# A change to a kernel

A Trainium2 kernel in raw Bass. Each change is traced through the code before it is run; then its result is given, and at the end why.

## The inputs

From the reference program:

~~~python
D_MODEL = 2048
BATCH = 1
SEQ = 256
DEPTH = 2
D_MIX = D_MODEL
EPS = 1e-6
SWA_HEAD_DIM = 64
SWA_HEADS = D_MIX // 2 // SWA_HEAD_DIM
SWA_KV_HEADS = 4
SWA_GROUP = SWA_HEADS // SWA_KV_HEADS
SWA_WIDTH = SWA_HEADS * SWA_HEAD_DIM
SWA_KV_WIDTH = SWA_KV_HEADS * SWA_HEAD_DIM
WINDOW = 128
ROT_DIM = SWA_HEAD_DIM // 4
ROPE_THETA = 500000.0
SG_WIDTH = D_MIX // 4
SG_GROUPS = 8
SG_GROUP_DIM = SG_WIDTH // SG_GROUPS
SG_CHUNK = 128
GLA_HEADS = 4
GLA_WIDTH = D_MIX // 4
GLA_DV = GLA_WIDTH // GLA_HEADS
GLA_DK = GLA_DV // 2
GLA_KEY_WIDTH = GLA_HEADS * GLA_DK
GLA_GATE_RANK = 16
GLA_GATE_TAU = 16.0
GLA_CHUNK = 64
IN_SIZES = (SWA_WIDTH, SWA_KV_WIDTH, SWA_KV_WIDTH,
            SG_WIDTH, SG_WIDTH,
            GLA_KEY_WIDTH, GLA_KEY_WIDTH, GLA_WIDTH,
            GLA_GATE_RANK,
            D_MIX)
IN_PROJ_WIDTH = SWA_WIDTH + 2 * SWA_KV_WIDTH + 2 * SG_WIDTH + 2 * GLA_KEY_WIDTH + GLA_WIDTH + GLA_GATE_RANK + D_MIX
CHUNK = 64
Q_BLOCK = 128
HA = 8
HB = 4
def setup_inputs(seed=0):
    out = dict(first_inputs(seed))
    for name, value in second_inputs(seed + 1).items():
        if name != "x":
            out[name + "_2"] = value
    return out
def setup_inputs(seed=0):
    import zlib
    import numpy as np
    out = dict(_drawn_inputs(seed))
    spreads = {}
    factors = {'swa_sinks': 7.861,
     'sg_ln_g': 6.328,
     'sg_ln_b': 8.0,
     'gla_b_gate': 3.141,
     'gla_norm_g': 2.973,
     'attn_norm_2': 3.655,
     'q_a_norm_2': 8.0,
     'kv_a_norm_2': 8.0,
     'lambda_q1_2': 7.929,
     'lambda_q2_2': 3.064,
     'lambda_k2_2': 3.648,
     'diff_subln_2': 5.616,
     'rel_bias_2': 7.268,
     'final_norm_2': 2.797}
    for name, (base, spread) in spreads.items():
        noise = np.random.default_rng([zlib.crc32(name.encode()), seed]).standard_normal(out[name].shape)
        drawn = base * np.exp(spread * noise) if base else spread * noise
        out[name] = __import__('jax').numpy.asarray(drawn.astype(out[name].dtype))
    for name, factor in factors.items():
        out[name] = (out[name] * factor).astype(out[name].dtype)
    return out
~~~

## The kernel

This version passes the check below. Parts that the changes do not touch are left out, as marked.

~~~python
from contextlib import ExitStack
import itertools
import math
import numpy as np
import concourse.bass as bass
from concourse import mybir
F32 = mybir.dt.float32
F32R = mybir.dt.float32r
I32 = mybir.dt.int32
ACT = mybir.ActivationFunctionType
ALU = mybir.AluOpType
AX = mybir.AxisListType
P = 128
TOK = 2
D = 2048
KC = D // P
DEPTH = 2
EPS = 1e-6
BIG = 1e30
RAW_SLOTS = 10
# ... lines 21 to 26 stand in the diff
HD = 64
QH, KVH = 16, 4
C_Q, C_K, C_V, C_SU, C_SV, C_CQ, C_CK, C_CV, C_CG, C_Z = 0, 1024, 1280, 1536, 2048, 2560, 2816, 3072, 3584, 3600
# ... lines 30 to 32 left out
LEVELS = 7
# ... lines 34 to 87 left out
class Tally:
    def __init__(self):
        self.n = {}
    def __call__(self, sem, by=1):
        self.n[sem.name] = self.n.get(sem.name, 0) + by
        return self.n[sem.name]
    def so_far(self, sem):
        return self.n.get(sem.name, 0)
QUARTERS = 4
QC = KC // QUARTERS
# ... lines 98 to 123 left out
def group_major(w, k0, chunks, col0, ncols, width):
    per, tiles = per_group(width), ncols // width
    v = w[k0 * P:(k0 + chunks) * P, col0:col0 + ncols].reshape(chunks, P, tiles, width)
    return np.concatenate([v[k:k + per].transpose(2, 1, 0, 3).reshape(tiles, -1) for k in range(0, chunks, per)], axis=1)
def heads_apart(w, first):
    v = w.reshape(*w.shape[:2], HA, -1)
# ... lines 130 to 136 stand in the diff
        self.tiles = ncols // width
# ... lines 138 to 151 stand in the diff
    ctx = ExitStack()
    with ctx:
        cursor = [(nc.sbuf_base + 63) // 64 * 64]
        made = {}
        def at(name, shape, dt, offset):
            made[name] = nc.alloc_sbuf_tensor_at(name, shape, dt, offset=offset)
            return made[name]
# ... lines 159 to 164 left out
        class Area:
            def __init__(self, start):
                self.start = self.end = start
            def __call__(self, name, shape, dt=F32):
                t = at(name, shape, dt, self.end)
                self.end += (4 * words(shape) + 31) // 32 * 32
                return t
# ... lines 172 to 179 left out
        stat = sb("stat", [P, 64])
# ... lines 181 to 189 left out
        hT_at = cursor[0]
        hT_both = sb("hT_both", [P, KC, 2, 2 * P], F32R)
        hT_hi, hT_lo = hT_both[:, :, 0], hT_both[:, :, 1]
        raw = sb("raw", [P, RAW_SLOTS, GROUP])
        w_lo = at("w_lo", [P, RAW_SLOTS, GROUP], F32R, cursor[0] - 4 * RAW_SLOTS * GROUP)
        def blocks(ring, slot, cnt, width):
            return ring[:, slot, 0:cnt * width].rearrange("p (c n) -> p c n", n=width)
        w_hi = sb("w_hi", [P, SPLIT_SLOTS, GROUP], F32R)
        def hi_blocks(slot, cnt, width):
            pitch = (width + 3) // 4 * 4
            return blocks(w_hi, slot, cnt, pitch)[:, :, 0:width]
# ... lines 201 to 246 left out
        probs2 = A2("probs2", [P, 4, COLS])
# ... lines 248 to 264 left out
        dtmp = A2v("dtmp", [P, 2, P])
        A2m = Area(work_at)
# ... lines 267 to 273 stand in the diff
        assert A3.end <= hT_at + 2 * 4 * KC * 2 * P
        for area, end in ((A1, nc.sbuf_usable_end), (A2, nc.sbuf_usable_end), (A2m, nc.sbuf_usable_end),
                          (A1k, A1.end), (A2v, kv_at + 4 * 2 * HA * VA)):
            assert area.end <= end, (area.start, area.end, end)
        ps = ctx.enter_context(nc.psum_tensor("ps", [P, 8, COLS], F32))
        def sem(name):
            return ctx.enter_context(nc.semaphore(name))
        raw_landed = [sem(f"raw_landed{i}") for i in range(RAW_SLOTS)]
        class S:
# ... lines 283 to 290 left out
            hi_ready = sem("hi_ready")
            group_read = sem("group_read")
            group_multiplied = sem("group_multiplied")
            act_evacuated = sem("act_evacuated")
            dve_evacuated = sem("dve_evacuated")
            act_bank_filled = sem("act_bank_filled")
            act_bank_drained = sem("act_bank_drained")
# ... lines 298 to 300 left out
            dve_step = sem("dve_step")
            pool_step = sem("pool_step")
            lhs_hi = sem("lhs_hi")
# ... lines 304 to 323 left out
            u_ready = sem("u_ready")
            u_rounded = sem("u_rounded")
            u_split = sem("u_split")
            rstd_squared = sem("rstd_squared")
            lam_in = sem("lam_in")
            lam_exp = sem("lam_exp")
            tables = sem("tables")
            final_ready = sem("final_ready")
# ... lines 332 to 337 stand in the diff
            out_squared = sem("out_squared")
            out_scaled = sem("out_scaled")
# ... lines 340 to 347 left out
        jobs = {}
# ... lines 349 to 351 left out
        group_at = []
# ... lines 353 to 362 left out
        def plan(*parts, mods=()):
            steps = []
# ... lines 365 to 374 left out
            for step, (_, _, times) in enumerate(steps):
# ... lines 376 to 379 left out
                while loaded <= min(step + AHEAD, len(steps) - 1):
                    job, q, _ = steps[loaded]
# ... lines 382 to 398 left out
        def product(name, lhs, **how):
            _, _, _, chunks, col0, ncols, width = shapes[name]
            return Job(name, io[f"w_{name}"], chunks, ncols, width, lhs, col0=col0, **how)
        parts = [(product(f"in{'abcd'[q]}0", hT, lhs0=q * QC, evac="dve" if q else "act", pinned=True),
# ... lines 403 to 410 left out
        for l in range(DEPTH):
            parts += [(job, ()) for job in (
                product(f"c2{l}", hT), product(f"in2{l}", hT),
                product(f"uqn{l}", cT), product(f"uqr{l}", cT), product(f"ukn{l}", cT, lhs0=3),
                product(f"uv{l}", cT, lhs0=3), product(f"rest2{l}", hT),
# ... lines 416 to 422 stand in the diff
            for job in jobs_:
                for q, (i, j) in enumerate(job.steps()):
                    yield job, i, j, job.L + q
        lead_first, lead_at = {}, {}
        def lead(name, *steps, first=0, at=lead_at):
            for b, L in enumerate(steps):
                at.setdefault(L, []).append((jobs[name], first + b))
        def after(name, *steps):
            return [jobs[name].L + k for k in steps]
# ... lines 432 to 438 left out
        for l in range(DEPTH):
            lead(f"out{l}", *after(f"out{l}", -5, -4, -3, -2, -1, 0, 3, 4))
            lead(f"uqn{l}", *after(f"uqn{l}", -3, -2))
            lead(f"oa{l}", *after(f"oa{l}", -4, -3, -2, -1))
# ... lines 443 to 449 stand in the diff
        up_at = {job.L + job.steps().index((i, len(job.groups) - 1)) + (1 if job.paired and i == 0 else 2): (job, i)
# ... lines 451 to 462 stand in the diff
                next(steps)
        def finish(steps):
            for _ in steps:
# ... lines 466 to 468 left out
        class Walk:
            def __init__(self, *steps):
                self.steps, self.at = steps, 0
            def upto(self, L):
                while self.at < L:
                    for s_ in self.steps:
                        next(s_)
                    self.at += 1
# ... lines 477 to 481 left out
        def pinned(job, i):
            return job.pinned and i == job.turns
        def bank(job, i, t):
            if job.swept and i == 2 or pinned(job, i):
                return 4 + t
            return 2 * ((job.T + i) % 2) + t
# ... lines 488 to 491 left out
        class Mixer:
# ... lines 493 to 507 left out
            def joined(self, s):
# ... lines 509 to 521 left out
        def own(m, t, hs):
# ... lines 523 to 605 left out
        def _(sp):
# ... lines 607 to 624 left out
        def _(pool):
# ... lines 626 to 661 left out
            for l in range(DEPTH):
# ... lines 663 to 666 left out
                rsqrt(4, 4)
                pool.wait_ge(S.mla_done, l + 1)
                pool.dma_start(bias_c[:], io["rel"][l]).then_inc(S.rows_landed, 16)
# ... lines 670 to 676 stand in the diff
        @block.scalar
        def _(act):
            n = Tally()
# ... lines 680 to 693 stand in the diff
                if kind == "ina":
                    for t in range(TOK):
                        c = i * job.width
                        a = act.activation(proj[:, t, c:c + job.width], ps[:, bank(job, i, t), 0:job.width], ACT.Copy)
                    a.then_inc(S.act_evacuated, 1)
                    return
                if kind in ("in", "rest"):
                    c0, c1 = job.col0 + i * job.width, job.col0 + (i + 1) * job.width
                    pieces = [(max(c0, a), min(c1, b), g) for a, b, g in ((0, C_SU, False), (C_SU, C_CQ, True), (C_CQ, C_Z, False))
                              if max(c0, a) < min(c1, b)]
                    pieces = [(t, *piece) for t in range(TOK) for piece in pieces]
                    for k, (t, a, b, g) in enumerate(pieces):
                        ins = act.activation(proj[:, t, a:b], ps[:, bank(job, i, t), a - c0:b - c0],
                                             ACT.Gelu_apprx_tanh if g else ACT.Copy)
                        if k < len(pieces) - 1:
                            link(ins)
                    ins.then_inc(S.act_evacuated, 1)
                    return
                if kind in ("uqn", "ukn"):
                    b, dst = bank(job, i, 0), (qaT if kind == "uqn" else kaT)[:, 4 * i:4 * i + 4]
                    act.activation(dst.rearrange("p h n -> p (h n)"), ps[:, b:b + 2].rearrange("p b n -> p (b n)"), ACT.Copy
                                   ).then_inc(S.act_evacuated, 1)
                    return
                for t in range(TOK):
                    src = ps[:, bank(job, i, t), 0:job.width]
                    c = job.col0 + i * job.width
                    f, scale = ACT.Copy, 1.0
                    if kind == "z":
                        dst, f = proj[:, t, c:c + job.width], ACT.Silu
                    elif kind == "uqr":
                        dst = qr[:, t]
                    elif kind == "uv":
                        dst = kv[:, t, i * COLS:(i + 1) * COLS]
                    else:
                        if kind == "c2" and i == 0:
                            act.wait_ge(S.rstd_ready, rstd_value(l, 0))
                        dst, scale = proj2[:, t, c:c + job.width], stat[:, 8 + t:9 + t]
                    a = act.activation(dst, src, f, scale=scale)
                    a.then_inc(S.act_evacuated if t else S.act_step, 1)
                n(S.act_step)
            def split_bank(dst, b, scale=None, bias=None, layer=None):
# ... lines 735 to 744 left out
                else:
                    for c in range(2):
# ... lines 747 to 750 left out
                        a.then_inc(S.act_bank_drained if c else S.act_step, 1)
                    act.wait_ge(S.act_step, n(S.act_step))
                    act.wait_ge(S.act_bank_drained, n.so_far(S.act_bank_filled))
                act.activation(dst[:, 2 * b:2 * b + 2], hf[:, u % 2], ACT.Copy).then_inc(S.lhs_hi, 1)
            def copy_u(job, i):
                act.wait_ge(S.group_multiplied, tile_multiplied(job, i))
                if up_tiles(job, i) > 2:
                    act.wait_ge(S.u_split, up_tiles(job, i) - 2)
                b = bank(job, i, 0)
                act.activation(u[:, i % 2], ps[:, b:b + 2, 2 * P:4 * P], ACT.Copy).then_inc(S.u_copied, 1)
# ... lines 761 to 766 stand in the diff
            def square_sum(t, i, src, junk):
                act.activation(junk, src[:, t, i * COLS:(i + 1) * COLS], ACT.Square,
                               accum_out=stat[:, 16 + 4 * t + i:17 + 4 * t + i]).then_inc(S.squares_ready, 1)
                act.wait_ge(S.squares_ready, n(S.squares_ready))
            def squares_of(job, i, junk):
                act.wait_ge(S.dve_evacuated, job.E + i + 1)
                square_sums(i, x, junk)
            def tail(job, t):
                if job.kind == "out":
                    if t == 0:
                        act.wait_ge(S.out_scaled, job.layer + 1)
                    else:
                        act.wait_ge(S.group_multiplied, job.L + job.tiles * len(job.groups))
# ... lines 780 to 803 left out
            def split(job, b):
                l = job.layer
                if job.kind in ("ina", "inb", "inc", "ind", "in"):
                    split_bank(hT_hi, b, hcol, mod[:, l], l)
                elif job.kind == "c2":
                    split_bank(hT_hi, b, cols2[:, l, 0:KC])
                elif job.kind == "uqn":
                    split_bank(cT_hi, b, cols2[:, l, 32:36])
                elif job.kind == "up":
                    split_bank(hT_hi, b, cols2[:, l, KC:2 * KC])
                else:
                    split_bank(hT_hi, b)
            def wide():
                prev = None
                for job, i, j, L, splits in ahead(order):
                    if prev and prev[0].kind == "ina" and j == 1:
                        evacuate(*prev)
                        prev = None
# ... lines 822 to 842 left out
                    last = len(job.groups) - 1
                    if prev and (j == min(5 if job.kind == "c2" else 1, last) or job.swept):
                        evacuate(*prev)
                        prev = None
# ... lines 847 to 854 stand in the diff
            def bank_copy(dst, width=COLS, scale=1.0):
                parts_copy([(0, dst.shape[0], dst)], width, scale)
            def parts_copy(parts, width=COLS, scale=1.0):
                act.wait_ge(S.act_bank_filled, n(S.act_bank_filled))
# ... lines 859 to 864 left out
                a.then_inc(S.act_bank_drained, 1)
# ... lines 866 to 958 left out
            walk = Walk(wide())
# ... lines 960 to 980 left out
            for l in range(DEPTH):
                c2, oc_, up = (jobs[name] for name in (f"c2{l}", f"oc{l}", f"up{l}0"))
                walk.upto(c2.L + 2)
                if l == 0:
                    for i in range(D // COLS):
                        walk.upto(c2.L + 7 + i)
# ... lines 987 to 993 stand in the diff
                for j, (t, c0, c1) in enumerate(((0, C_CQ2, C_CKV), (1, C_CQ2, C_CKV), (0, C_CKV, C_KR), (1, C_CKV, C_KR))):
                    act.activation(kv[:, 0, 0:c1 - c0], proj2[:, t, c0:c1], ACT.Square, accum_out=stat[:, 4 + j:5 + j]
# ... lines 996 to 1005 left out
            act.wait_ge(S.rstd_ready, rstd_value(DEPTH, 1))
            act.activation(fx[:, 1, 0:FINAL], fx[:, 1, 0:FINAL], ACT.Copy, scale=stat[:, 9:10]).then_inc(S.late_ready, 1)
# ... lines 1008 to 1010 left out
        def _(dve):
            n = Tally()
# ... lines 1013 to 1024 stand in the diff
                return dve.scalar_tensor_tensor(out=x[:, t, k], in0=out_sb[:, t, k], scalar=stat[:, 8 + t:9 + t],
                                                in1=x[:, t, k], op0=ALU.mult, op1=ALU.add)
            def token_variance(t, parts=D // COLS):
                link(dve.tensor_reduce(stat[:, t:t + 1], stat[:, 16 + 4 * t:16 + 4 * t + parts], AX.X, ALU.add))
                variance([(t, t + 1, D)])
            def tail(job, t):
                i, l = job.tiles - 1, job.layer
                if t == 0:
                    dve.wait_ge(S.first_token, jobs_tailed.index(job.name) + 1)
                else:
                    dve.wait_ge(S.group_multiplied, job.L + job.tiles * len(job.groups))
# ... lines 1036 to 1067 left out
            def closing(job):
                i, last = job.tiles - 1, TOK * job.tiles
# ... lines 1070 to 1099 left out
            def down_sum(job, i, t):
                v = x[:, t, i * COLS:(i + 1) * COLS]
                dve.wait_ge(S.rstd_squared, job.layer + 1)
                return dve.scalar_tensor_tensor(out=v, in0=ps[:, bank(job, i, t)], scalar=stat[:, 56 + t:57 + t], in1=v,
                                                op0=ALU.mult, op1=ALU.add)
            def square_u(job, i):
                dve.wait_ge(S.u_copied, up_tiles(job, i))
                b, v = bank(job, i, 0), u[:, i % 2]
# ... lines 1108 to 1117 stand in the diff
                    dve.wait_ge(S.dve_evacuated, job.E + i)
                if job.kind == "out":
                    dve.wait_ge(S.gate_landed, 16 * (job.layer + 1))
                    dve.wait_ge(S.out_squared, TOK * (job.layer * job.tiles + i + 1))
                    for t in range(TOK):
                        a = scaled_sum(job, i, t)
                    a.then_inc(S.dve_evacuated, 1)
                    return
                if job.kind in ("inb", "inc", "ind"):
                    if job.kind == "inb":
                        dve.wait_ge(S.act_evacuated, jobs["ina0"].E + i + 1)
# ... lines 1129 to 1134 stand in the diff
                        a = down_sum(job, i, t)
                    else:
                        a = dve.tensor_tensor(v, v, ps[:, bank(job, i, t), 0:job.width], ALU.add)
                    if t == 0:
                        link(a)
                a.then_inc(S.dve_evacuated, 1)
# ... lines 1141 to 1147 left out
            def mod_product(l, block, part, G):
                dve.wait_ge(raw_landed[G % RAW_SLOTS], 16 * (G // RAW_SLOTS + 1))
# ... lines 1150 to 1156 left out
            def mod_pair(l, block, part, G):
# ... lines 1158 to 1163 left out
                if KC <= block < 2 * KC and block % QC == QC - 1:
                    dve.wait_ge(S.group_read, G + 2)
                    quarter_columns(l, (block - KC) // QC)
            def quarter_columns(l, q):
# ... lines 1168 to 1173 left out
                dve.scalar_tensor_tensor(out=hcol[:, k], in0=m[:, 1], scalar=1.0, in1=cols1[:, l, k],
                                         op0=ALU.add, op1=ALU.mult).then_inc(S.hcol_ready, 1)
            def y_part(l, k):
                at0, c, w = ((0, C_Q, 1024), (1024, C_SU, COLS), (1536, C_CV, COLS))[k]
                y = proj[:, :, C_Z + at0:C_Z + at0 + w]
                dve.wait_ge(S.act_evacuated, jobs[f"z{l}"].E + k + 2)
# ... lines 1180 to 1188 stand in the diff
                    for m in mods_at.get(L, ()):
                        mod_product(*m)
# ... lines 1191 to 1204 left out
                    last = len(job.groups) - 1
                    if prev and (j == (0 if prev[0].kind in ("ob", "oc") else min(2 if job.kind == "out" else 1, last)) or job.swept):
                        evacuate(*prev)
                        prev = None
                    if L - 2 in up_at:
                        split_u(*up_at[L - 2])
                    if L in up_at:
                        square_u(*up_at[L])
                    if j == last:
# ... lines 1214 to 1220 stand in the diff
                dve.wait_ge(S.rows_landed, 16 * (ROWS1 * DEPTH + ROWS2 * DEPTH + 1))
                dve.wait_ge(S.dve_evacuated, jobs["down11"].E + i + 1)
                k = slice(i * COLS, (i + 1) * COLS)
                return dve.tensor_tensor(fx[:, t, k], x[:, t, k], frow[:, k], ALU.mult)
            def split_bank(job, b):
# ... lines 1226 to 1228 left out
                dve.tensor_tensor(dst_lo[:, 2 * b:2 * b + 2], hf[:, u_ % 2],
                                  dst_hi[:, 2 * b:2 * b + 2].bitcast(F32), ALU.subtract).then_inc(S.lhs_ready, 1)
# ... lines 1231 to 1311 left out
            def join(g):
                t, hs = dif.groups[g]
                nh, r = len(hs), g % 4
                first, second = dif.e(g), dif.e(g + 1)
# ... lines 1316 to 1569 left out
            walk = Walk(wide())
            for l in range(DEPTH):
# ... lines 1572 to 1581 left out
                dve.wait_ge(S.group_read, mod_at[l, 3 * KC - 1, 1] + 1)
# ... lines 1583 to 1586 left out
                if l:
                    walk.upto(jobs["c20"].L + 1)
                    update_tiles(l, (2, 3))
                dve.wait_ge(S.x_ready, 4 * (l + 1))
# ... lines 1591 to 1597 stand in the diff
                variance([(4, 6, C_CKV), (6, 8, C_KR - C_CKV)])
                walk.upto(c2.L + 19)
                rstd()
                for j, (t, c0, c1) in enumerate(((0, C_CQ2, C_CKV), (1, C_CQ2, C_CKV), (0, C_CKV, C_KR), (1, C_CKV, C_KR))):
                    c = proj2[:, t, c0:c1]
                    dve.tensor_scalar(c, c, stat[:, 12 + j:13 + j], None, ALU.mult).then_inc(S.c_scaled, 1)
# ... lines 1604 to 1617 left out
        def _(pe):
# ... lines 1619 to 1629 left out
            def dve_done():
                pe.wait_ge(S.dve_bank_drained, n.so_far(S.dve_bank_filled))
            def transposes(sources, rows=P):
                b = act_bank()
                for j, s in enumerate(sources):
                    mm = pe.transpose(ps[0:rows, b, j * P:(j + 1) * P], s, ident)
                mm.then_inc(S.act_bank_filled, 1)
            def multiply(job, i, j, L, led_to):
# ... lines 1638 to 1640 left out
                elif j == 0 and T >= 2 and not pinned(job, i):
                    before = next(b for b in order if b.T <= T - 2 < b.T + b.turns)
                    if before.kind == "out":
                        pe.wait_ge(S.out_squared, TOK * (before.layer * before.tiles + T - 2 - before.T + 1))
                    pe.wait_ge(S.act_evacuated if before.evac == "act" else S.dve_evacuated,
                               before.E + T - 2 - before.T + 1)
                if job.kind == "up":
                    high_turned(job, i, j, L, led_to)
                    q = L - job.L
                    if q % 2 or job.paired and q == 0:
                        for back in (1, 0) if q > 1 or not job.paired else (0,):
                            i_, j_ = job.steps()[q - back]
                            low_turned(job, i_, j_, L - back).then_inc(S.group_multiplied, 1)
# ... lines 1654 to 1659 stand in the diff
                if not job.in_tail(i, j):
                    group_product(job, i, j, L, range(TOK), led_to).then_inc(S.group_multiplied, 1)
                    return
                mm = group_product(job, i, j, L, (0,), led_to)
                if j == len(job.groups) - 1:
                    mm.then_inc(S.first_token, 1)
                    for back in reversed(range(job.tail)):
                        group_product(job, i, j - back, L - back, (1,)).then_inc(S.group_multiplied, 1)
            def group_product(job, i, j, L, tokens, led_to=None):
                hi, lo = job.lhs
# ... lines 1670 to 1678 left out
                pe.wait_ge(S.hi_ready, L + 1)
# ... lines 1680 to 1683 left out
                pe.wait_ge(S.group_read, group_at[L] + 1)
                for c, t, o in terms:
                    pe.matmul(o, rows(hi, c, t), wl[:, c], start=False, stop=False)
                if led_to:
                    pe.wait_ge(S.lhs_ready, led_to[1])
# ... lines 1689 to 1694 stand in the diff
                pe.wait_ge(S.hi_ready, L + 1)
                if led_to:
# ... lines 1697 to 1701 left out
            def low_turned(job, i, j, L):
                k0, cnt = job.groups[j]
                wl = blocks(w_lo, group_at[L] % RAW_SLOTS, cnt, job.width)
                pe.wait_ge(S.group_read, group_at[L] + 1)
                for c in range(cnt):
                    for f in range(2):
                        mm = pe.matmul(ps[:, bank(job, i, f), 0:2 * P], wl[:, c, f * P:(f + 1) * P], hT_hi[:, k0 + c],
                                       start=False, stop=k0 + c == job.chunks - 1)
                return mm
            def heads_product(job, i, j, L, led_to):
# ... lines 1712 to 1729 left out
                for c, h, o in terms:
                    mm = pe.matmul(o, wh[:, c, h * P:(h + 1) * P], cT_lo[:, at0 + c], start=False,
# ... lines 1732 to 1762 left out
            def turn(job, b):
# ... lines 1764 to 1766 left out
                elif kind in ("ina", "in"):
                    pe.wait_ge(S.xn_ready, 4 * l + b // 2 + 1)
# ... lines 1769 to 1774 stand in the diff
                    pe.wait_ge(S.c_scaled, 4 * (l + 1))
                elif kind == "oa":
# ... lines 1777 to 1800 left out
            fill, product = fills(), products()
            walk = Walk(fill, product)
# ... lines 1803 to 1810 left out
            def attention(m, l):
# ... lines 1812 to 1839 left out
                for s in range(len(m.groups) + m.lags[l]):
                    if s < len(m.groups):
# ... lines 1842 to 1847 left out
                        for j, w, q, k, first, last in m.scores(t, hs):
                            mm = pe.matmul(o[:, j:j + w], q, k, start=first, stop=last)
# ... lines 1850 to 1860 left out
            def half_scores(m, g):
# ... lines 1862 to 1864 left out
                for a, j, q, k in half_heads(m, t, hs):
                    mm = pe.matmul(ps[:, banks[a], j * nk:(j + 1) * nk], q, k, start=j == 0 or m is not mla, stop=m is not mla)
                    if j == len(hs) - 1 and m is not mla:
                        mm.then_inc(S.dve_bank_filled, 1)
                for a in range(2) if m is mla else ():
                    for j, h in enumerate(m.groups[g + a][1]):
                        q, k = mla.full(t, h)
                        mm = pe.matmul(ps[:, banks[a], j * nk:(j + 1) * nk], q, k, start=False, stop=j == len(hs) - 1)
# ... lines 1873 to 2025 left out
~~~

## The check

Each version is built for the chip and then run in the instruction-level simulator with its race detector on. The run must end, and the outputs must be finite and agree with the reference within bounds. A version can fail by a data race, a semaphore race, a deadlock, NaN or inf, wrong values, a read of memory that it has not written, or a refusal by the build. The simulator fills memory that was never written with NaN and refuses most reads of bytes that still belong to an earlier tile.

## Change 1, to the kernel above

~~~diff
--- before.py
+++ after.py
@@ -21,6 +21,7 @@
 SPLIT_SLOTS = 4
 AHEAD = 2
 TAIL = 4
+QUADS = ((2, 5, 8), (2, 4, 6, 8, 10))
 GROUP = 1024
 COLS = 512
 LINE = 512
@@ -130,7 +131,7 @@
     return np.concatenate([part.reshape(*w.shape[:2], -1) for part in (v[..., :first], v[..., first:])], axis=2)
 class Job:
     def __init__(self, name, w, chunks, ncols, width, lhs, col0=0, lhs0=0, evac="act", swept=False,
-                 pinned=False, tail=0, paired=False):
+                 pinned=False, tail=0, paired=False, joined=0, quads=()):
         self.name, self.w, self.chunks, self.width, self.lhs = name, w, chunks, width, lhs
         self.kind = name.rstrip("01")
         self.layer = int(name[len(self.kind)])
@@ -138,14 +139,24 @@
         self.col0, self.lhs0, self.evac, self.swept, self.pinned = col0, lhs0, evac, swept, pinned
         self.turns = self.tiles - pinned
         self.tail, self.paired = tail, paired
+        self.joined, self.quads = joined, quads
         per = per_group(width)
         self.groups = [(k, min(per, chunks - k)) for k in range(0, chunks, per)]
     def steps(self):
         tiles, groups = range(self.tiles), range(len(self.groups))
+        if self.joined:
+            return ([(2 * p + a, j) for p in range(self.joined) for j in groups for a in range(2)]
+                    + [(i, j) for i in tiles[2 * self.joined:] for j in groups])
         if self.paired:
             return ([(0, 0), (0, 1), (1, 0), (1, 1)] + [(i, j) for j in groups[2:] for i in tiles[:2]]
                     + [(i, j) for i in tiles[2:] for j in groups])
         return [(i, j) for j in groups for i in tiles] if self.swept else [(i, j) for i in tiles for j in groups]
+    def together(self, i):
+        return i < 2 * self.joined
+    def seven(self, i, j):
+        return self.together(i) and j in self.quads
+    def after_quads(self, i, j):
+        return 2 * (j - max(self.quads) - 1) + i % 2 if self.together(i) else -1
     def in_tail(self, i, j):
         return i == self.tiles - 1 and j >= len(self.groups) - self.tail
 def build(nc, io):
@@ -267,7 +278,20 @@
         u = A2m("u", [P, 2, 2, 2 * P])
         uT_hi = A2m("uT_hi", [P, UPC // P, 2 * P], F32R)
         uT_lo = A2m("uT_lo", [P, UPC // P, 2 * P], F32R)
-        junk_m = A2m("junk_m", [P, COLS])
+        sums, sums_lo, sums_hi, combos, combos_lo, combos_hi, part_sums = [], [], [], [], [], [], []
+        for h, quads in enumerate(QUADS):
+            A2s = Area(A2m.end)
+            Ac = Area(hT_at) if h else A2s
+            for made_, name, dt in ((combos, "combos", F32), (combos_hi, "combos_hi", F32R)):
+                made_.append(Ac(f"{name}{h}", [P, 3, COLS], dt))
+            start = Ac.end - 2 * 4 * 3 * COLS
+            combos_lo.append(at(f"combos_lo{h}", [P, 3, COLS], F32R, start))
+            part_sums.append(at(f"parts{h}", [P, 4, COLS], F32, start))
+            sums_lo.append(at(f"sums_lo{h}", [P, len(quads), 4, P], F32R, A2s.end))
+            sums.append(A2s(f"sums{h}", [P, len(quads), 4, P]))
+            sums_hi.append(A2s(f"sums_hi{h}", [P, len(quads), 4, P], F32R))
+            assert A2s.end <= nc.sbuf_usable_end, (h, A2s.end)
+        junk_m = at("junk_m", [P, COLS], F32, hT_at + 2 * 4 * KC * 2 * P - 4 * COLS)
         A3 = Area(hT_at)
         frow = A3("frow", [P, D])
         fx = A3("fx", [P, TOK, D])
@@ -332,6 +356,16 @@
             mla_done = sem("mla_done")
             yd_ready = sem("yd_ready")
             pair_joined = sem("pair_joined")
+            combined = sem("combined")
+            combos_rounded = sem("combos_rounded")
+            combos_split = sem("combos_split")
+            combos_multiplied = sem("combos_multiplied")
+            sums_ready = sem("sums_ready")
+            sums_rounded = sem("sums_rounded")
+            sums_split = sem("sums_split")
+            part_copied = sem("part_copied")
+            parts_drained = sem("parts_drained")
+            part_added = sem("part_added")
             gelu_ready = sem("gelu_ready")
             c_ready = sem("c_ready")
             c_scaled = sem("c_scaled")
@@ -416,7 +450,8 @@
                 *[product(f"{name}{l}", hT, lhs0=k0, evac="dve") for name, k0 in (("oa", 0), ("ob", 8), ("oc", 12))],
                 *[job for h in range(2) for job in (
                     product(f"up{l}{h}", hT, evac="dve", paired=h == 0),
-                    product(f"down{l}{h}", (uT_hi, uT_lo), evac="dve", tail=TAIL if l == DEPTH - 1 and h else 0))])]
+                    product(f"down{l}{h}", (uT_hi, uT_lo), evac="dve", tail=TAIL if l == DEPTH - 1 and h else 0,
+                            joined=1 if l == DEPTH - 1 and h else 2, quads=QUADS[h]))])]
         plan(*parts, mods=mods)
         assert not mods
         def each_group(jobs_):
@@ -443,7 +478,7 @@
             lead(f"ob{l}", *after(f"ob{l}", -4, -3), first=4)
             lead(f"oc{l}", *after(f"oc{l}", -4, -3), first=6)
             lead(f"up{l}0", *after(f"up{l}0", -4, -3, -2, -1, 0, 1, 2, 3))
-        lead("c21", *after("c21", -8, -7, -6, -5, -4, -3, 3, 4))
+        lead("c21", *after("c21", -4, -3, -2, -1, 1, 2, 3, 4))
         led = {job.name for at in (lead_first, lead_at) for steps in at.values() for job, _ in steps}
         y_at = {L: (l, k) for l in range(DEPTH) for k, L in enumerate(after(f"out{l}", -9, -5, 1))}
         ups = [jobs[f"up{l}{h}"] for l in range(DEPTH) for h in range(2)]
@@ -451,12 +486,25 @@
                  for job in ups for i in range(job.tiles)}
         def up_tiles(job, i):
             return ups.index(job) * job.tiles + i + 1
+        downs = [jobs[f"down{l}{h}"] for l in range(DEPTH) for h in range(2)]
+        summed = {(job.layer, int(job.name[-1]), j): k
+                  for k, (job, j) in enumerate((job, j) for job in downs for j in job.quads)}
+        quad_at = {L: k for k, L in enumerate(L for job in downs for q, (i, j) in enumerate(job.steps())
+                                              for L in (job.L + q,) if i % 2 and job.seven(i, j))}
+        superpairs = {(job.name, p): k for k, (job, p) in enumerate((job, p) for job in downs for p in range(job.joined))}
+        def quad_of(i, L):
+            return quad_at[L if i % 2 else L + 1]
+        def last_quad(job, p):
+            return quad_at[job.L + job.steps().index((2 * p + 1, max(job.quads)))]
+        def sums_of(job, i):
+            down = jobs["down" + job.name[-2:]]
+            return down.quads.index(i) if i in down.quads else None
         def ahead(jobs_):
             groups = list(each_group(jobs_))
             upto = 0
             for q, group in enumerate(groups):
                 end = min(q + AHEAD + 1, len(groups))
-                yield (*group, [(job, j, L) for job, i, j, L in groups[upto:end]])
+                yield (*group, groups[upto:end])
                 upto = end
         def take(steps, k):
             for _ in range(k):
@@ -670,7 +718,7 @@
                 pool.dma_start(subln[:], io["diff_subln_2"][l].partition_broadcast(P)).then_inc(S.rows_landed, 16)
                 rsqrt(8)
                 rsqrt(2)
-            pool.wait_ge(S.group_multiplied, jobs["down11"].L)
+            pool.wait_ge(S.group_multiplied, jobs["down11"].L + 2 * len(jobs["down11"].groups))
             pool.dma_start(frow[:], io["final_norm_2"].partition_broadcast(P)).then_inc(S.rows_landed, 16)
             rsqrt(1, 0)
             rsqrt(1, 1)
@@ -680,14 +728,23 @@
             def link(ins):
                 ins.then_inc(S.act_step, 1)
                 act.wait_ge(S.act_step, n(S.act_step))
-            def hi(job, j, L):
+            def hi(job, i, j, L):
                 G = group_at[L]
+                if job.seven(i, j) and i % 2:
+                    act.wait_ge(S.combined, 4 * quad_of(i, L) + 2)
                 act.wait_ge(raw_landed[G % RAW_SLOTS], 16 * (G // RAW_SLOTS + 1))
                 if L >= SPLIT_SLOTS:
                     act.wait_ge(S.group_multiplied, L - SPLIT_SLOTS + 1)
                 c, w = job.groups[j][1], job.width
                 act.activation(hi_blocks(L % SPLIT_SLOTS, c, w), blocks(raw, G % RAW_SLOTS, c, w), ACT.Copy
                                ).then_inc(S.hi_ready, 1)
+                if job.seven(i, j) and i % 2:
+                    h = int(job.name[-1])
+                    act.wait_ge(S.combined, 4 * quad_of(i, L) + 4)
+                    act.activation(combos_hi[h][:], combos[h][:], ACT.Copy).then_inc(S.combos_rounded, 1)
+            def copy_part(job, p):
+                act.wait_ge(S.combos_multiplied, last_quad(job, p) + 1)
+                act.activation(part_sums[int(job.name[-1])][:, 0], ps[:, 4], ACT.Copy).then_inc(S.part_copied, 1)
             def evacuate(job, i):
                 act.wait_ge(S.group_multiplied, tile_multiplied(job, i))
                 kind, l = job.kind, job.layer
@@ -761,6 +818,10 @@
             def round_u(job, i):
                 act.wait_ge(S.u_ready, up_tiles(job, i))
                 act.activation(uT_hi[:, 2 * i:2 * i + 2], u[:, i % 2], ACT.Copy).then_inc(S.u_rounded, 1)
+                q, h = sums_of(job, i), int(job.name[-1])
+                if q is not None:
+                    act.wait_ge(S.sums_ready, 4 * (summed[job.layer, h, i] + 1))
+                    act.activation(sums_hi[h][:, q], sums[h][:, q], ACT.Copy).then_inc(S.sums_rounded, 1)
             def square_sums(i, src, junk):
                 for t in range(TOK):
                     square_sum(t, i, src, junk)
@@ -847,8 +908,14 @@
                     if job.kind == "out" and i and j == 1:
                         act.wait_ge(S.group_multiplied, tile_multiplied(job, i - 1))
                         out_squares(job, i - 1)
-                    if i and j == 3 and job.kind == "down" and job.name[-1] == "1":
-                        squares_of(job, i - 1, junk_m[:])
+                    if job.joined and job.after_quads(i, j) == 1:
+                        copy_part(job, i // 2)
+                    if i >= 2 and i % 2 == 0 and j == 3 and job.name == "down01":
+                        for done in range(2):
+                            squares_of(job, done, junk_m[:])
+                    if i >= 2 and j == 3 and job.name == "down11":
+                        for done in range(2) if i == 2 else (2,):
+                            squares_of(job, done, junk_m[:])
                     if j == last:
                         prev = (job, i) if job.evac == "act" and not pinned(job, i) else None
                     yield
@@ -987,7 +1054,8 @@
                         act.wait_ge(S.x_ready, 4 * (DEPTH - 1) + i + 1)
                         square_sums(i, x, probs2[:, 0])
                 else:
-                    squares_of(jobs[f"down{l - 1}1"], 3, probs2[:, 0])
+                    for done in (2, 3):
+                        squares_of(jobs[f"down{l - 1}1"], done, probs2[:, 0])
                 walk.upto(c2.L + 18)
                 act.wait_ge(S.act_step, n.so_far(S.act_step))
                 act.wait_ge(S.act_evacuated, c2.E + 2)
@@ -1013,12 +1081,62 @@
             def link(ins):
                 ins.then_inc(S.dve_step, 1)
                 dve.wait_ge(S.dve_step, n(S.dve_step))
-            def lo(job, j, L):
+            def lo(job, i, j, L):
+                if job.seven(i, j) and i % 2 == 0:
+                    combine(job, i, L)
                 dve.wait_ge(S.hi_ready, L + 1)
                 c, w, s = job.groups[j][1], job.width, L % SPLIT_SLOTS
                 r = group_at[L] % RAW_SLOTS
                 dve.tensor_tensor(blocks(w_lo, r, c, w), blocks(raw, r, c, w), hi_blocks(s, c, w).bitcast(F32),
                                   ALU.subtract).then_inc(S.group_read, 1)
+                if job.seven(i, j) and i % 2:
+                    h = int(job.name[-1])
+                    dve.wait_ge(S.combos_rounded, quad_of(i, L) + 1)
+                    dve.tensor_tensor(combos_lo[h][:], combos[h][:], combos_hi[h][:].bitcast(F32), ALU.subtract
+                                      ).then_inc(S.combos_split, 1)
+            def combine(job, i, L):
+                h, q = int(job.name[-1]), quad_of(i, L)
+                e = combos[h]
+                first, second = (blocks(raw, group_at[L + a] % RAW_SLOTS, 2, COLS) for a in range(2))
+                b11, b21, b12, b22 = first[:, 0], first[:, 1], second[:, 0], second[:, 1]
+                for G in (group_at[L], group_at[L + 1]):
+                    dve.wait_ge(raw_landed[G % RAW_SLOTS], 16 * (G // RAW_SLOTS + 1))
+                if q:
+                    dve.wait_ge(S.combos_multiplied, q)
+                if h:
+                    dve.wait_ge(S.group_multiplied, job.L)
+                dve.tensor_tensor(e[:, 0], b22, b12, ALU.subtract).then_inc(S.combined, 1)
+                dve.wait_ge(S.combined, 4 * q + 1)
+                dve.tensor_tensor(b12, b12, b11, ALU.subtract).then_inc(S.combined, 1)
+                dve.wait_ge(S.combined, 4 * q + 2)
+                dve.tensor_tensor(e[:, 1], b22, b12, ALU.subtract).then_inc(S.combined, 1)
+                dve.wait_ge(S.combined, 4 * q + 3)
+                dve.tensor_tensor(e[:, 2], b21, e[:, 1], ALU.subtract).then_inc(S.combined, 1)
+                dve.wait_ge(S.combined, 4 * q + 4)
+            def take_parts(job, p, k):
+                h, sp = int(job.name[-1]), superpairs[job.name, p]
+                own, u3, mixed, both = (part_sums[h][:, b] for b in (0, 2, 1, 3))
+                if k == 0:
+                    dve.wait_ge(S.combos_multiplied, last_quad(job, p) + 1)
+                    dve.wait_ge(S.part_copied, sp + 1)
+                    link(dve.tensor_tensor(mixed, ps[:, 6], own, ALU.add))
+                    link(dve.tensor_tensor(u3, ps[:, 7], mixed, ALU.add))
+                    return
+                if k == 1:
+                    dve.tensor_tensor(both, ps[:, 5], u3, ALU.add).then_inc(S.dve_step, 1)
+                    n(S.dve_step)
+                    dve.tensor_tensor(mixed, ps[:, 5], mixed, ALU.add).then_inc(S.parts_drained, 1)
+                    dve.wait_ge(S.parts_drained, sp + 1)
+                    dve.wait_ge(S.dve_step, n.so_far(S.dve_step))
+                    return
+                t = k - 2
+                dve.wait_ge(S.rstd_squared, job.layer + 1)
+                dve.wait_ge(S.dve_evacuated, job.E)
+                for a, v in enumerate(((own, mixed), (u3, both))[t]):
+                    i = 2 * p + a
+                    to = x[:, t, i * COLS:(i + 1) * COLS]
+                    dve.scalar_tensor_tensor(out=to, in0=v, scalar=stat[:, 56 + t:57 + t], in1=to, op0=ALU.mult, op1=ALU.add
+                                             ).then_inc(S.part_added, 1)
             def scaled_sum(job, i, t):
                 return dve.tensor_tensor(out_sb[:, t, i * COLS:(i + 1) * COLS], ps[:, bank(job, i, t)], gp[i], ALU.mult)
             def update(t, k):
@@ -1108,10 +1226,28 @@
                 dve.tensor_tensor(v, ps[:, b:b + 2, 0:2 * P], v, ALU.add).then_inc(S.dve_evacuated, 1)
                 dve.wait_ge(S.dve_evacuated, job.E + i + 1)
                 dve.scalar_tensor_tensor(out=v, in0=v, scalar=0.0, in1=v, op0=ALU.max, op1=ALU.mult).then_inc(S.u_ready, 1)
+                q, h = sums_of(job, i), int(job.name[-1])
+                if q is None:
+                    return
+                dve.wait_ge(S.u_ready, up_tiles(job, i))
+                done = 4 * summed[job.layer, h, i]
+                a11, a12, a21, a22 = v[:, 0, 0:P], v[:, 1, 0:P], v[:, 0, P:2 * P], v[:, 1, P:2 * P]
+                to = sums[h][:, q]
+                dve.tensor_tensor(to[:, 2], a11, a21, ALU.subtract).then_inc(S.sums_ready, 1)
+                dve.tensor_tensor(to[:, 0], a21, a22, ALU.add).then_inc(S.sums_ready, 1)
+                dve.wait_ge(S.sums_ready, done + 2)
+                dve.tensor_tensor(to[:, 1], to[:, 0], a11, ALU.subtract).then_inc(S.sums_ready, 1)
+                dve.wait_ge(S.sums_ready, done + 3)
+                dve.tensor_tensor(to[:, 3], a12, to[:, 1], ALU.subtract).then_inc(S.sums_ready, 1)
             def split_u(job, i):
                 dve.wait_ge(S.u_rounded, up_tiles(job, i))
                 k = slice(2 * i, 2 * i + 2)
                 dve.tensor_tensor(uT_lo[:, k], u[:, i % 2], uT_hi[:, k].bitcast(F32), ALU.subtract).then_inc(S.u_split, 1)
+                q, h = sums_of(job, i), int(job.name[-1])
+                if q is not None:
+                    dve.wait_ge(S.sums_rounded, summed[job.layer, h, i] + 1)
+                    dve.tensor_tensor(sums_lo[h][:, q], sums[h][:, q], sums_hi[h][:, q].bitcast(F32), ALU.subtract
+                                      ).then_inc(S.sums_split, 1)
             def evacuate(job, i):
                 dve.wait_ge(S.group_multiplied, tile_multiplied(job, i))
                 if job.E + i:
@@ -1129,6 +1265,8 @@
                     v, b = proj[:, :, i * job.width:(i + 1) * job.width], bank(job, i, 0)
                     dve.tensor_tensor(v, v, ps[:, b:b + TOK, 0:job.width], ALU.add).then_inc(S.dve_evacuated, 1)
                     return
+                if job.kind == "down" and job.together(i):
+                    dve.wait_ge(S.part_added, 4 * (superpairs[job.name, i // 2] + 1))
                 for t in range(TOK):
                     v = x[:, t, i * job.width:(i + 1) * job.width]
                     if job.kind == "down":
@@ -1180,9 +1318,12 @@
                 dve.tensor_tensor(y, y, proj[:, :, c:c + w], ALU.mult).then_inc(S.y_ready, 1)
             def wide():
                 prev = None
+                ended = []
                 for job, i, j, L, splits in ahead(order):
                     if job.tail > 1 and i == job.tiles - 1 and j >= len(job.groups) - TOK:
                         tail(job, j - len(job.groups) + TOK)
+                    if ended and ended[0][2] <= L:
+                        evacuate(*ended.pop(0)[0:2])
                     if prev and prev[0].kind in ("inb", "inc", "ind") and j == 1:
                         evacuate(*prev)
                         prev = None
@@ -1214,7 +1355,14 @@
                         prev = (job, i) if job.evac == "dve" and job.kind != "up" and not pinned(job, i) else None
                         if job.tail and i == job.tiles - 1:
                             prev = None
-                    if job.name == "down11" and i and j in (3, 5):
+                        if job.together(i):
+                            prev = None
+                            ended.append((job, i, L + 2))
+                    if job.joined and 2 <= job.after_quads(i, j) < 6:
+                        take_parts(job, i // 2, job.after_quads(i, j) - 2)
+                    if job.name == "down11" and i == 2 and j in (3, 5, 7, 9):
+                        final_columns(j // 7, j // 2 % 2 if j > 5 else j // 4)
+                    if job.name == "down11" and i == 3 and j in (3, 5):
                         final_columns(i - 1, j // 4)
                     yield
             def final_columns(i, t):
@@ -1591,7 +1739,7 @@
             for l in range(DEPTH):
                 lam_init = 0.8 - 0.6 * math.exp(-0.3 * l)
                 c2, up = jobs[f"c2{l}"], jobs[f"up{l}0"]
-                walk.upto(c2.L + (2 if l else 11))
+                walk.upto(c2.L + (5 if l else 11))
                 x_variance()
                 walk.upto(c2.L + 18)
                 dve.wait_ge(S.squares_ready, n(S.squares_ready, 4))
@@ -1654,6 +1802,10 @@
                     return
                 if job.kind == "down" and i == 0:
                     pe.wait_ge(S.u_split, up_tiles(ups[2 * job.layer + int(job.name[-1])], j))
+                if job.seven(i, j):
+                    if i % 2:
+                        seven_products(job, i // 2, j, L)
+                    return
                 if job.kind in ("uqn", "ukn"):
                     heads_product(job, i, j, L, led_to).then_inc(S.group_multiplied, 1)
                     return
@@ -1689,6 +1841,48 @@
                 for c, t, o in terms:
                     mm = pe.matmul(o, rows(lo, c, t), wh[:, c], start=False, stop=stop and c == cnt - 1)
                 return mm
+            def seven_products(job, p, j, L):
+                h, q = int(job.name[-1]), quad_at[L]
+                first, last = j == min(job.quads), j == max(job.quads)
+                if first:
+                    dve_done()
+                    pe.wait_ge(S.act_bank_drained, n.so_far(S.act_bank_filled))
+                    if superpairs[job.name, p]:
+                        pe.wait_ge(S.parts_drained, superpairs[job.name, p])
+                if p == 0:
+                    pe.wait_ge(S.sums_split, summed[job.layer, h, j] + 1)
+                at = job.quads.index(j)
+                def left(k, t):
+                    c = job.groups[j][0] + k
+                    return [v[:, c, t * P:(t + 1) * P] for v in job.lhs]
+                def total(k):
+                    return [v[h][:, at, k] for v in (sums_hi, sums_lo)]
+                (hi0, lo0), (hi1, lo1) = ((hi_blocks((L - b) % SPLIT_SLOTS, 2, COLS), blocks(w_lo, group_at[L - b] % RAW_SLOTS, 2, COLS))
+                                          for b in (1, 0))
+                c11, c21 = (ps[:, bank(job, 2 * p, t)] for t in range(TOK))
+                c12 = ps[:, bank(job, 2 * p + 1, 0)]
+                plain = [(ps[:, 4], left(0, 0), hi0[:, 0], lo0[:, 0], True), (c11, left(1, 0), hi0[:, 1], lo0[:, 1], False),
+                         (c12, total(3), hi1[:, 1], lo1[:, 1], False), (ps[:, 5], total(0), hi1[:, 0], lo1[:, 0], True)]
+                mixed = [(o, a, combos_hi[h][:, k], combos_lo[h][:, k], own)
+                         for k, (o, a, own) in enumerate(((ps[:, 7], total(2), True), (ps[:, 6], total(1), True), (c21, left(1, 1), False)))]
+                pe.wait_ge(S.hi_ready, L + 1)
+                for o, a, w, _, own in plain:
+                    pe.matmul(o, a[0], w, start=own and first, stop=False)
+                pe.wait_ge(S.group_read, group_at[L] + 1)
+                for o, a, _, w, own in plain:
+                    pe.matmul(o, a[0], w, start=False, stop=False)
+                for o, a, w, _, own in plain:
+                    mm = pe.matmul(o, a[1], w, start=False, stop=own and last)
+                mm.then_inc(S.group_multiplied, 2)
+                pe.wait_ge(S.combos_rounded, q + 1)
+                for o, a, w, _, own in mixed:
+                    pe.matmul(o, a[0], w, start=own and first, stop=False)
+                pe.wait_ge(S.combos_split, q + 1)
+                for o, a, _, w, own in mixed:
+                    pe.matmul(o, a[0], w, start=False, stop=False)
+                for o, a, w, _, own in mixed:
+                    mm = pe.matmul(o, a[1], w, start=False, stop=own and last)
+                mm.then_inc(S.combos_multiplied, 1)
             def high_turned(job, i, j, L, led_to):
                 k0, cnt = job.groups[j]
                 wh = hi_blocks(L % SPLIT_SLOTS, cnt, job.width)
@@ -1769,6 +1963,8 @@
                 elif kind == "c2" and l == 0:
                     pe.wait_ge(S.x_ready, 4 * (DEPTH - 1) + b // 2 + 1)
                 elif kind in ("c2", "up"):
+                    if kind == "c2":
+                        pe.wait_ge(S.parts_drained, superpairs["down01", 1] + 1)
                     last = jobs[f"down{l - 1}1" if kind == "c2" else f"oc{l}"]
                     pe.wait_ge(S.dve_evacuated, last.E + b // 2 + 1)
                 elif kind == "uqn":
~~~

### Trace

1. The diff in order.
 - `QUADS`: h=0 takes j 2,5,8; h=1 takes 2,4,6,8,10.
 - `Job`: `joined` and `quads`; the steps interleave tiles 2p and 2p+1.
 - SBUF: `sums*`, `combos*` and `part_sums`. The h=1 combos start at `hT_at`, and `junk_m` moves to the last 2048 bytes of hT.
 - Ten semaphores.
 - Down jobs become joined, and the `c21` leads become -4..-1, 1..4.
 - Index maps are added, and `ahead` now yields i.
 - Pool: the frow wait moves.
 - ACT: `hi`, `copy_part`, `round_u`, and new places for the squares.
 - DVE: `lo`, `combine`, `take_parts`, sums, deferred evacuation, final columns, and c2.L+5.
 - PE: `seven_products` on banks 4 to 7, and a `parts_drained` wait before c2 turns.

2. Algebra. The sums are S1=a21+a22, S2=S1-a11, S3=a11-a21 and S4=a12-S2. The combos are e0=b22-b12, T1=b12-b11 (in place), e1=b22-T1 and e2=b21-e1. Bank 4 holds a11·b11, bank 5 S1·T1, bank 6 S2·e1, bank 7 S3·e0. c11 receives a12·b21, c12 receives S4·b22, c21 receives a22·e2. `mixed` = bank 6 + bank 4, and `u3` = bank 7 + `mixed`. Then `both` = bank 5 + `u3` is the rest of c22, and bank 5 + `mixed` is the rest of c12. The scatter pairs (own, mixed) with token 0 and (u3, both) with token 1. The values agree.

3. Does `combine` alter raw data before `hi` or after `lo`? It runs before `lo` of the even step, while both raw groups are intact. The odd `hi` waits `S.combined >= 4*q+2`, so it rounds T1. `w_lo` aliases raw, but the even `lo` is issued after `combine` waits for 4q+4. This closes.

4. Can the skipped even step stall the split ring? Take quad steps L-1 and L. `hi(L)` waits for `group_multiplied` L-3, and the earlier steps have already brought it to L-1. The plain products then add 2, giving L+1. No cycle. They consume both `hi` slots and both `w_lo` slots before that increment. As weights the mixed products read only combos, and their reuse waits on `combos_multiplied`.

5. Do banks 4 to 7 clash? The first quad waits for both drained counts and, after the first superpair, for `parts_drained`. DVE increments `parts_drained` after reading bank 5, and it waited on `part_copied` first, so bank 4 is covered. Banks 6 and 7 were read in linked steps before it. The four plain down accumulators occupy banks 0 to 3. This closes.

6. Can `part_sums` be overwritten by the next superpair? For h=0, p=1, step (2,2) has index 4 in the pair, and its `combine` runs at DVE iteration 2. Tile evacuations at iterations 0 and 1 have waited for all `part_added`. This closes.

7. Layout of the h=1 buffers. `combos1` and `combos_hi1` take 6·2048 bytes from `hT_at`. `start` is therefore `hT_at`, and `part_sums[1]` covers `hT_at` to +8192. `hT_both` has 2·256·4 = 2048 bytes per chunk, so blocks 0 to 3 of `part_sums[1]` are exactly chunks 0 to 3 of hT. The first use waits `group_multiplied >= job.L`, after up is done.

8. Who else writes those chunks? Let C be `c21.L` and N the group count of `down01`. UPC is in a left-out line; `after_quads` reaches 5 at j=13, so N is at least 14, and a natural half of 4096 rows gives N=16. For p=1, (3,13) is then step C-5. `take_parts` runs k=0 at C-8, k=1 at C-7, k=2 at C-6 and k=3 at C-5. The k=2 call reads own and mixed (chunks 0 and 1), and k=3 reads u3 and both (chunks 2 and 3).

9. The `c21` leads start at C-4: b=0 writes hT chunks 0 and 1, and b=1 at C-3 writes chunks 2 and 3, through ACT `act.activation(dst[:, 2*b:2*b+2], hf[...])`. Does anything hold ACT until k=2 and k=3 have read? PE's turn waits `S.parts_drained >= superpairs["down01",1]+1` = 4, raised in k=1, before either read. It also waits `dve_evacuated >= last.E + 1` for b 0 and 1, which is tile 0 from the first half. Neither covers `part_added`.

10. Do the weight counters help indirectly? DVE issues `lo` two steps ahead and takes parts at the end of an iteration. `lo(C-3)` is issued in iteration C-5 before k=3, and `lo(C-2)` after it. Only a dependence on `group_read` for C-2 proves k=3 finished. PE before the product of C-4 has needed at most `lo(C-5)`, issued at iteration C-7. ACT's `hi(C-2)` at C-4 waits for C-5 products, proving only `lo(C-6)`. For b=1 at C-3 the proof advances by one step and still does not reach C-2. A smaller N moves the reads still later. The left-out lines of `split_bank` could hold another wait; none of the printed ones does.

11. A contrast is the frow DMA over the same 8192 bytes. It waits for all 32 joined steps, and step 31 needed `lo(31)` from iteration 29, after k=3 at iteration 27. That overlap closes, while the c21 one lacks the margin.

12. `junk_m`: squares of tiles 0 and 1 run at (2,3) in `down01`, after up has finished. Chunk 15 is refilled later: its hi half by ACT, which has waited for `squares_ready` after each square, and its lo half by DVE after `lhs_hi`. This closes, as far as A3's printed members show: frow and fx end at +24576, below +30720.

13. Progress around c21. Tile 3's last step is C-1, so DVE evacuates it at iteration C+1, inside `upto(C+5)`. ACT, stopped after iteration C+1, has issued `hi` up to C+3, which DVE needs for `lo(C+3)`. ACT then waits for that evacuation and resumes. No deadlock appears.

14. Ranking. Arithmetic, ring counts and PSUM banks hold. The exposed place is ACT's rewriting of hT chunks 0 to 3 for `c21` against DVE's `scalar_tensor_tensor` reads of `part_sums[1]`: two engines, the same bytes, and only `parts_drained`, which precedes the reads. The Trainium skill's architecture overview says the engines run in parallel and meet only through semaphores. The expected first failure is a data race, with some doubt left for hidden waits.

Verdict before the run: it fails with a data race (chance of passing: 36 in 100).

### Result

The version failed with a data race.

~~~text
RaceCondition: Single-core race (core 0)
WRITE(hT_both_64) without proper synchronization with prior op READ(parts1_128) which is DVE instruction #1703, but this WRITE is only synchronized with DVE instructions through #1701.
Prior Instruction I-10932 : DVE TensorScalarPtr wait:S[dve_evacuated]>=77 out=[dt.float32@x_63_set+1024:[[4096, 128], [1, 512]]] in=[dt.float32@parts1_128_set:[[2048, 128], [1, 512]], dt.float32@stat_55_set+56:[[64, 128], [1, 1]], dt.float32@x_63_set+1024:[[4096, 128], [1, 512]]] op0=AluOpType.mult reverse0=False op1=AluOpType.add reverse1=False apply_transpose=False is_tensor_scalar_addr=False is_scalar_tensor_tensor=True is_tensor_tensor_scan=False negate_second_output=False  update:S[part_added]++1
Current Instruction I-5730 : ACT Activation wait:S[act_bank_drained]>=124 out=[dt.float32r@hT_both_64_set:[[8192, 128], [512, 2], [1, 256]]] in=[dt.float32@hf_68_set:[[1024, 128], [1, 512]], 0, 1, 0] func=ActivationFunctionType.Copy  update:S[lhs_hi]++1
~~~

## Trying a fix

Step 9 found it: the ACT write is the `c21` rounding into `hT_both`. DVE read #1703, at `x` offset +1024, is tile 2's `own` add; synchronization reaches #1701 only. PE's `c2` turn must wait for `part_added`, four increments per superpair, before filling ACT's bank.

~~~diff
--- before.py
+++ after.py
@@ -1965,5 +1965,5 @@
                 elif kind in ("c2", "up"):
                     if kind == "c2":
-                        pe.wait_ge(S.parts_drained, superpairs["down01", 1] + 1)
+                        pe.wait_ge(S.part_added, 4 * (superpairs["down01", 1] + 1))
                     last = jobs[f"down{l - 1}1" if kind == "c2" else f"oc{l}"]
                     pe.wait_ge(S.dve_evacuated, last.E + b // 2 + 1)
~~~

Count 16 needs all four adds of `down01`'s second superpair, so every `part_sums[1]` read precedes the transposes and ACT's write. DVE waited on `parts_drained` before those adds, so the PSUM banks stay covered. The adds end in iteration C-5, which needs products only through C-7, so the turn at C-4 should not deadlock. The next `part_added` increments follow DVE's own wait for 16. Later faults and left-out code remain the risk. Chance of passing: 77 in 100.

The patched version passed the check.

The run confirms that moving the `c2` turn to `part_added` orders the reads before the refill; the patched version was not run on a chip. It cures the fault and still covers `parts_drained`. The turn for b=0, which refills chunks 0 and 1 alone, could go after k=2, at count 14; waiting for 16 gives up its overlap with k=3. The forecast's "C-5" and "C-7" rest on N=16, a guess at left-out lines.

## Why change 1 failed

The rule comes from the message and the overview of the Trainium skill: engines run in parallel, and unsynchronised access to the same memory is a real hazard. A semaphore that says the PSUM banks have been read says nothing of later reads of their SBUF copies. Before the change no partial sums lay over hT, and `down01` added its tiles to `x` straight from PSUM, so a refill of hT had no such read to wait for. A chip could read overwritten partial sums if ACT got ahead; not run.

The trace in hindsight. Steps 7 to 10 decided it.

Step 10's "Only a dependence on `group_read` for C-2 proves k=3 finished" holds only for the weight counters that the step asks about: outside them `part_added` at 16 proves it directly, and the patched version uses exactly that, in PE's turn.

N=16 in step 8 was a guess, since `UPC` is left out; step 10's possible other wait in `split_bank` was also unprinted. The failing run settles that no such wait covered #1703. The pass of the patched version supports the closings on banks, ring and progress in the simulator. The b=1 overlap with chunks 2 and 3 is not named by the message; the patched version's wait covers it.

To carry over. When a scratch buffer is laid over an operand that a later product refills, check that the refilling engine waits for the last read of the bytes it overwrites, directly or through a chain of waits, and not merely for the semaphore that frees the PSUM banks copied into the scratch.
